# A change to a kernel

A Trainium2 kernel in raw Bass. Each change is traced through the code before it is run; then its result is given, and at the end why.

## The inputs

From the reference program:

~~~python
D_MODEL = 1024
BATCH = 1
SEQ = 512
DEPTH = 2
N_MIXERS = 2
N_A_LAYERS = (DEPTH + 1) // 2
N_B_LAYERS = DEPTH // 2
EPS = 1e-6
HG_HEADS = 6
HG_KDIM = 128
HG_VDIM = 128
HG_CHUNK = 64
HG_F = HG_HEADS * HG_KDIM
HG_V = HG_HEADS * HG_VDIM
MLA_HEADS = 6
MLA_Q_LORA = 384
MLA_KV_LORA = 256
MLA_NOPE = 128
MLA_ROPE = 64
MLA_QK = MLA_NOPE + MLA_ROPE
MLA_VDIM = 128
ROPE_THETA = 10000.0
Q_BLOCK = 128
MEM_LEN = 256
MEM_HEADS = 4
MEM_HDIM = 64
MEM_W = MEM_HEADS * MEM_HDIM
MIX_W = 768
OUT_W = MIX_W + MEM_W
HG_IN_W = 2 * HG_F + 2 * HG_V + MEM_W
MLA_IN_W = MLA_Q_LORA + MLA_KV_LORA + MLA_ROPE + MEM_W
D_FF = 2816
CONV_W = 3
DEPTH_2 = 1
CTX_LEN = 256
GRID_W = 64
W_CONV = 512
W_FNO = 512
N_FGROUPS = 4
N_HEADS = 8
HEAD_DIM = 64
W_ATTN = N_HEADS * HEAD_DIM
WIN_H = 8
WIN_W = 16
Q_BLOCK_W = 16
K_BLOCK_W = 2 * WIN_W
N_BRANCH = 3
NEG_INF = -1e30
D_IN = 4 * W_CONV + 2 * W_FNO + 4 * W_ATTN + N_BRANCH * D_MODEL
KV_LO = 4 * W_CONV + 2 * W_FNO + W_ATTN
def setup_inputs(seed=0):
    out = dict(first_inputs(seed))
    for name, value in second_inputs(seed + 1).items():
        if name != "x":
            out[name + "_2"] = value
    return out
def setup_inputs(seed=0):
    import zlib
    import numpy as np
    out = dict(_drawn_inputs(seed))
    spreads = {}
    factors = {'mix_norm_g': 3.416,
     'ffn_norm_g': 2.847,
     'mem_norm_g': 8.0,
     'mem_q_norm_g': 8.0,
     'mem_k_norm_g': 8.0,
     'conv_b': 2.941,
     'hg_lb_logits': 2.729,
     'hg_out_norm_g': 4.768,
     'mla_qa_norm_g': 8.0,
     'mla_kva_norm_g': 8.0,
     'mla_q_norm_g': 8.0,
     'mla_k_norm_g': 8.0,
     'ctx_2': 8.0,
     'c_ctx_2': 3.944,
     'norm_g_2': 5.454,
     'b_ada_2': 8.0,
     'b_in_2': 8.0,
     'b_conv_2': 64.0,
     'rpb_2': 200.0,
     'w_br_c_2': 2.769}
    for name, (base, spread) in spreads.items():
        noise = np.random.default_rng([zlib.crc32(name.encode()), seed]).standard_normal(out[name].shape)
        drawn = base * np.exp(spread * noise) if base else spread * noise
        out[name] = __import__('jax').numpy.asarray(drawn.astype(out[name].dtype))
    for name, factor in factors.items():
        out[name] = (out[name] * factor).astype(out[name].dtype)
    return out
~~~

## The kernel

This version passes the check below. Parts that the changes do not touch are left out, as marked.

~~~python
from contextlib import ExitStack
import numpy as np
import concourse.bass as bass
from concourse import mybir
from concourse.alu_op_type import AluOpType as ALU
F32, F32R, U32, I32 = mybir.dt.float32, mybir.dt.float32r, mybir.dt.uint32, mybir.dt.int32
ACT = mybir.ActivationFunctionType
AX = mybir.AxisListType.X
P, T, D, KC = 128, 512, 1024, 8
NMEM = 256
FF = 2816
FC = FF // P
HH = 6
# ... lines 14 to 21 left out
S_O0 = S_Z0B + 7
S_U0 = S_O0 + 4
S_D0 = S_U0 + 22
S_Z1 = S_D0 + 16
S_UQ = S_Z1 + 4
S_UKV = S_UQ + 3
S_O1 = S_UKV + 3
S_U1 = S_O1 + 4
S_D1 = S_U1 + 22
# ... lines 31 to 47 left out
for _name, _c in VEC:
    VOFF[_name] = _n
# ... lines 50 to 56 stand in the diff
    _n += _c
NC = _n
NC0 = COFF["b64"]
TWO_PI = 2 * np.pi
# ... lines 61 to 64 left out
class Chain:
    def __init__(self, eng, sem):
        self.eng, self.sem, self.n = eng, sem, 0
    def __call__(self, ins):
        self.n += 1
        ins.then_inc(self.sem, 1)
        self.eng.wait_ge(self.sem, self.n)
def build(nc, dr, out):
    KB = 1024
    base = 16512
    RAW, WHI, WLO, HR, XT, CONST, SCR, WORK = (base + KB * k for k in (0, 16, 32, 48, 80, 96, 106, 118))
    def at(name, off, shape, dt=F32):
        return nc.alloc_sbuf_tensor_at(name, shape, dt, offset=off)
# ... lines 78 to 80 left out
    hh = at("hh", HR, [P, KC, T], F32R)
    hl = at("hl", HR + 16 * KB, [P, KC, T], F32R)
    xT = at("xT", XT, [P, KC, T])
    con = at("con", CONST, [P, NC])
# ... lines 85 to 91 stand in the diff
    sqacc, rstd = scr[:, 0, :], scr[:, 1, :]
    tb = [scr[:, 2, :], scr[:, 3, :]]
    def w(name, kb, shape, dt=F32):
        return at(name, WORK + int(kb * KB), shape, dt)
# ... lines 96 to 104 left out
    hq, hk, hb, hgate = (w(n, k, [P, HH, T]) for n, k in (("hq", 0), ("hk", 12), ("hb", 24), ("hgate", 36)))
    hv = w("hv", 48, [P, 4, HH * P])
    hA = w("hA", 60, [P, HH, T])
    qm0 = w("qm0", 72, [P, 2, T])
    km0 = w("km0", 84, [P, 2, NMEM])
# ... lines 110 to 115 stand in the diff
    z1 = w("z1", 0, [P, 8, T])
    mqn, mqr, mkn, mkr = (w("mqn", 16, [P, HH, T]), w("mqr", 28, [P, 3, T]), w("mkn", 34, [P, HH, T]),
                          w("mkr", 46, [P, 3, T]))
    mv = w("mv", 52, [P, 4, HH * P])
    cosT, sinT = w("cosT", 64, [P, T]), w("sinT", 66, [P, T])
# ... lines 121 to 126 stand in the diff
    wq, wk, wcz, wvr = (w(n, k, [P, 4, T]) for n, k in (("wq", 0), ("wk", 8), ("wcz", 16), ("wvr", 24)))
    vtok = w("vtok", 32, [P, 8, T])
# ... lines 129 to 154 left out
    ps = nc.alloc_psum_tensor("ps", [P, 8, T], F32)
    def cc(name, a=0, n=None):
        return con[:, COFF[name] + a:COFF[name] + a + (n or dict(CON)[name])]
    def vv(name, j=0, n=1):
        return vec[:, VOFF[name] + j:VOFF[name] + j + n]
# ... lines 160 to 166 left out
    with ExitStack() as ctx:
        def sem(name):
            return ctx.enter_context(nc.semaphore(name))
        raw_ready = [sem("raw_ready0"), sem("raw_ready1")]
        hi_ready, lo_ready = sem("hi_ready"), sem("lo_ready")
        used = sem("used")
        emptied = sem("emptied")
        x_in, v_in, c_in, k_in, m_in = (sem(n) for n in ("x_in", "v_in", "c_in", "k_in", "m_in"))
# ... lines 175 to 180 stand in the diff
        f_acc, f_tap, f_conv, f_silu, f_g, f_hi, f_lo = (sem(n) for n in ("f_acc", "f_tap", "f_conv", "f_silu", "f_g", "f_hi", "f_lo"))
        g_act, g_dve = sem("g_act"), sem("g_dve")
        lv_k, lv_q, lv_t, lv_mm, lv_cp = (sem(n) for n in ("lv_k", "lv_q", "lv_t", "lv_mm", "lv_cp"))
        st_tr, st_tc, st_kv, st_s = (sem(n) for n in ("st_tr", "st_tc", "st_kv", "st_s"))
        ho_mm, ho_cp = sem("ho_mm"), sem("ho_cp")
        ada_in = [sem(f"ada_in{i}") for i in range(3)]
        ada_used, ada_cs, ada_row, ada_t, mod_ready = (sem(n) for n in ("ada_used", "ada_cs", "ada_row", "ada_t", "mod_ready"))
        sc_ready, mx_ready, ex_ready, pn_ready, tp_ready, pt_ready, pv_done, o_read = (
            sem(n) for n in ("sc_ready", "mx_ready", "ex_ready", "pn_ready", "tp_ready", "pt_ready", "pv_done", "o_read"))
        bm_ready, ctx_used = sem("bm_ready"), sem("ctx_used")
        w_sc, w_mx, w_ex, w_pn, w_tp, w_pt, w_pv, w_o = (
            sem(n) for n in ("w_sc", "w_mx", "w_ex", "w_pn", "w_tp", "w_pt", "w_pv", "w_o"))
        pos_in, rp_d, rp_a, rot_mm, rot_rd, kq_ready = (sem(n) for n in ("pos_in", "rp_d", "rp_a", "rot_mm", "rot_rd", "kq_ready"))
        q_act = sem("q_act")
        ctx_in, b_in, dft_in = sem("ctx_in"), sem("b_in"), sem("dft_in")
        vt_c, vt_tr, vt_ev = sem("vt_c"), sem("vt_tr"), sem("vt_ev")
        df_mm, df_ev, df_w = sem("df_mm"), sem("df_ev"), sem("df_w")
        half_used, half_taken = sem("half_used"), sem("half_taken")
        y_tr, y_ev, out_done = sem("y_tr"), sem("y_ev"), sem("out_done")
        block = ctx.enter_context(nc.Block())
# ... lines 201 to 212 stand in the diff
        Q_BF = Q_BA + 4
        Q_M2 = Q_BF + 4
        A_M0, A_MLA, A_M1 = 0, 16, 40
        G_M0, G_MLA, G_M1 = 0, 2, 8
# ... lines 217 to 240 left out
        def _(sp):
# ... lines 242 to 247 left out
            def load_many(s0, n, dram):
                wd = dram.shape[2]
                i0 = 0
# ... lines 251 to 253 left out
                with sp.Fori(0, (n - i0) // 2) as i:
                    for u in range(2):
                        s = s0 + i0 + u
                        src = dram[bass.ds(2 * i + (i0 + u), 1), :, :].rearrange("a p n -> (a p) n")
                        sp.wait_ge(lo_ready, 2 * i + (s - 1))
# ... lines 259 to 268 left out
        def _(pe):
            mm = nc.tensor.matmul
            def three(o, wsl, asl, K, moving_w=False):
                for k in range(K):
                    for n, (a, b) in enumerate(((0, 0), (0, 1), (1, 0))):
                        l, r = (wsl(a, k), asl(b, k)) if not moving_w else (asl(b, k), wsl(a, k))
                        last = mm(o, l, r, start=(k == 0 and n == 0), stop=(k == K - 1 and n == 2))
                return last
            def wv(par, cols, width=256, off=0, n=P):
# ... lines 278 to 297 stand in the diff
                        body((S + 1) % 2).then_inc(used, 1)
                        i0 = 2
                elif i0:
                    pe.wait_ge(lo_ready, S + 1)
                    body(S % 2).then_inc(used, 1)
                m = (n - i0) // 2
                if m == 0:
                    return
                if m == 1:
                    for u in range(2):
                        s = S + i0 + u
                        pe.wait_ge(emptied, max(s - lead, S - 1 if early else S))
                        pe.wait_ge(lo_ready, s + 1)
                        body(s % 2).then_inc(used, 1)
                    return
                with pe.Fori(0, m) as i:
                    for u in range(2):
                        s = S + i0 + u
                        pe.wait_ge(emptied, 2 * i + (s - lead))
                        pe.wait_ge(lo_ready, 2 * i + (s + 1))
                        body(s % 2).then_inc(used, 1)
            def plain(par, act=None, K=8):
                a = act or hv_()
                for b in range(2):
                    last = three(ps[:, 2 * par + b, :], wv(par, 256, off=b * P), a, K)
                return last
# ... lines 324 to 339 left out
            def norm_sum(n):
                pe.wait_ge(sq_added, 8 * n + 7)
# ... lines 342 to 354 stand in the diff
            def mid_slot(s):
                if s > 1:
                    pe.wait_ge(emptied, s - 1)
                pe.wait_ge(lo_ready, s + 1)
                plain(s % 2).then_inc(used, 1)
# ... lines 360 to 371 left out
            mm(ps[:, 4, 0:NMEM], cc("ones"), msq[:, 2, :], start=True, stop=True).then_inc(sum_ready, 1)
# ... lines 373 to 476 left out
            def attention(kind, U0, G0, scores, pv, ready=None):
                us = units(kind)
                for n in range(len(us) + 3):
                    if n < len(us):
                        u = U0 + n
                        if n == 0 and ready:
                            ready()
                        if u >= 3:
                            pe.wait_ge(ex_ready, u - 2)
                        scores(n, 4 + u % 3).then_inc(sc_ready, 1)
                    if 2 <= n < len(us) + 2:
                        u = U0 + n - 2
                        pe.wait_ge(pn_ready, u + 1)
                        if u >= 2:
                            pe.wait_ge(pt_ready, u - 1)
                        b = (7, 3)[u % 2]
                        for j in range(us[n - 2][0]):
                            last = nc.tensor.transpose(ps[:, b, j * P:(j + 1) * P], prs[kind][:, u % 3, j * P:(j + 1) * P], cc("ident"))
                        last.then_inc(tp_ready, 1)
                    if n >= 3 and us[n - 3][2]:
                        g = G0 + us[n - 3][1]
                        pe.wait_ge(pt_ready, U0 + n - 2)
                        if g >= 2:
                            pe.wait_ge(*OREAD[g - 2])
                        pv(us[n - 3][1], g % 2).then_inc(pv_done, 1)
            OREAD = [(t_ready, q + 1) for q in (*range(Q_Y0 + 6, Q_Y0 + 8), *range(Q_Y1, Q_Y1 + 8))]
            prs = {"mem": pr0, "mla": pr1}
            def mem_attention(l, q, kmm, vmm):
# ... lines 505 to 514 left out
                prs["mem"] = (pr0, pr1)[l]
                r = (H_QM0, H_QM1)[l]
# ... lines 517 to 526 stand in the diff
                        s = S_D + 2 * n
                        pe.wait_ge(emptied, 4 * i + (s - 2))
                        for hf in range(2):
                            pe.wait_ge(lo_ready, 4 * i + (s + hf + 1))
                            if n == 0 and hf == 1:
                                pe.wait_ge(f_lo, 22 * layer + 22)
                            par = (s + hf) % 2
                            for k in range(11):
                                for m, (a, b) in enumerate(((0, 0), (0, 1), (1, 0))):
                                    last = mm(ps[:, 4 + n, :], (whi, wlo)[a][:, par, k * P:(k + 1) * P],
# ... lines 537 to 545 stand in the diff
            def uq(par):
                for b in range(3):
                    last = three(ps[:, uq_bank(par, b), :], wv(par, 384, off=b * P), hv_(), 3)
                return last
            slot_loop(S_UQ, 3, uq)
            pe.wait_ge(split_done, Q_C1 + 5)
            def ukv(par):
                b0 = ukv_bank(par)
# ... lines 554 to 563 left out
            def rotate(n, x):
                if n:
                    pe.wait_ge(rot_rd, n)
                mm(ps[:, 6, :], cc("rot"), x, start=True, stop=True).then_inc(rot_mm, 1)
            pe.wait_ge(kq_ready, 1)
            pe.wait_ge(emptied, S_O1)
            rotate(0, z1[:, 5, :])
            def k_sums(h):
# ... lines 572 to 575 left out
                mm(ps[:, 4 + r % 2, :], *half(0, sqk[:])(0), start=False, stop=True).then_inc(hn_mm, HN_IN[r])
# ... lines 577 to 595 left out
            def mla_pv(h, b):
                for i in range(4):
                    t = slice(i * P, (i + 1) * P)
                    for j in range(i + 1):
                        last = mm(ps[:, b, t], mv[:, j, h * P:(h + 1) * P], pt1[h % 2][:, j, t], start=(j == 0), stop=(j == i))
# ... lines 601 to 609 stand in the diff
                    pe.wait_ge(ev, 12 + n - 1)
                for j in range(4):
# ... lines 612 to 620 left out
            pe.wait_ge(lo_ready, S_QKV + 3)
            pe.wait_ge(emptied, S_QKV + 1)
            plain(S_QKV % 2).then_inc(used, 1)
            pe.wait_ge(msq_added, 16)
            mm(ps[:, 6, 0:NMEM], cc("ones"), csq[:, 2, :], start=True, stop=True).then_inc(sum_ready, 1)
            def kv_ctx(par):
                pe.wait_ge(split_done, Q_CTX + 8)
# ... lines 628 to 631 left out
            for s in (S_QKV + 3, S_QKV + 4):
                pe.wait_ge(emptied, s - 1)
                pe.wait_ge(lo_ready, s + 1)
                plain(s % 2)
                kv_ctx(s % 2).then_inc(used, 1)
# ... lines 637 to 756 left out
        def _(pool):
# ... lines 758 to 794 left out
            def bias(p):
                cb, hp = p // 4, p % 4
                off = (0, -8, -8, -16)[cb] + 16
# ... lines 798 to 814 left out
        def _(act):
# ... lines 816 to 826 left out
            act.dma_start(mtok[:], dr["mem"].rearrange("a (t p) d -> p (a t) d", p=P)).then_inc(m_in, 16)
            load_ada(1)
            load_ada(2)
            def conv(s, i=None, step=2):
                k = 0 if i is None else i
                h = step // 2
                if s >= 2 or i is not None:
                    act.wait_ge(used, k * step + (s - 1))
                act.wait_ge(raw_ready[s % 2], k * (16 * h) + 16 * (s // 2 + 1))
                wd = DSLOT if i is None and (S_D0 <= s < S_Z1 or S_D1 <= s < S_QKV) else SLOT
                A(whi[:, s % 2, 0:wd], wraw[:, s % 2, 0:wd], ACT.Copy).then_inc(hi_ready, 1)
# ... lines 838 to 841 left out
            def hi(dst, src=None, wd=T):
                q = state["q"]
# ... lines 844 to 849 stand in the diff
                    i = 8 * n + k
                    if i >= 2:
                        act.wait_ge(sq_added, i - 1)
                    A(tb[k % 2], xT[:, k, :], ACT.Square).then_inc(sq_ready, 1)
            def rnorm(i, src, dst, scale, eps):
                act.wait_ge(sum_ready, i + 1)
                link(A(dst, src, ACT.Ln, bias=eps, scale=scale))
                A(dst, dst, ACT.Exp, scale=-0.5).then_inc(rstd_ready, 1)
            act.wait_ge(v_in, 16)
            A(cs, vv("cc", 0, 16), ACT.Silu).then_inc(ada_cs, 1)
# ... lines 860 to 899 left out
            def hn_ln(r, scale, eps):
# ... lines 901 to 904 left out
                A(rst(r), rst(r), ACT.Exp, scale=-0.5).then_inc(hn_rstd, 1)
            def hn_pipe(items):
                for n in range(len(items) + 1):
                    if n < len(items):
                        items[n][1]()
                    if n:
                        r, _, scale, eps, then = items[n - 1]
# ... lines 912 to 927 left out
            for n in range(HH):
                act.wait_ge(st_tr, n + 1)
                A(hkT[:, n, 0:3, :], ps[:, n % 2, 0:3 * P].rearrange("p (c k) -> p c k", k=P), ACT.Copy).then_inc(st_tc, 1)
            act.wait_ge(emptied, S_O0)
# ... lines 932 to 941 stand in the diff
                        u = U0 + n
                        wd = us[n][0] * P
                        act.wait_ge(mx_ready, u + 1)
                        if u >= 3:
                            act.wait_ge(tp_ready, u - 2)
                        A(prb[:, u % 3, 0:wd], ps[:, 4 + u % 3, 0:wd], ACT.Exp, bias=nmx[:, u % 4:u % 4 + 1],
                          accum_out=sm[:, u % 4:u % 4 + 1]).then_inc(ex_ready, 1)
                    if 2 <= n < len(us) + 2:
                        m = n - 2
                        u = U0 + m
                        act.wait_ge(tp_ready, u + 1)
                        w_ = pvbuf(m)
                        if w_:
# ... lines 955 to 970 stand in the diff
                    conv_upto(S + j + 1)
                    for k in (2 * j, 2 * j + 1):
                        i = 8 * n + k
                        if k == 6:
# ... lines 975 to 988 stand in the diff
                conv_upto(S + 1)
                with act.Fori(0, 11) as i:
                    for u in range(2):
                        s = S + u
                        par = s % 2
# ... lines 994 to 999 stand in the diff
                              scale=vec[:, bass.ds(2 * i + wc, 1)]).then_inc(f_acc, 1)
                        act.wait_ge(f_conv, 2 * i + (b0 + u + 1))
                        A(scr[:, 2 * u, :], scr[:, 2 * u, :], ACT.Silu).then_inc(f_silu, 1)
                        act.wait_ge(f_g, 2 * i + (b0 + u + 1))
# ... lines 1004 to 1026 stand in the diff
                A(dst[:], posf[:, j, :], ACT.Sin).then_inc(rp_a, 1)
            nc.scalar.preload_act_table_set("natural_log_exp_and_others")
            for s in range(S_Z1 + 3, S_UQ + 1):
                conv_upto(s)
            hn_sq_(H_C1, [(lambda j=j: act.wait_ge(emptied, S_Z1 + j // 2 + 1), z1[:, j, :]) for j in range(3)])
            hn_sq_(H_C1 + 1, [(lambda j=j: act.wait_ge(emptied, S_Z1 + 3), z1[:, 3 + j, :]) for j in range(2)])
# ... lines 1033 to 1041 left out
            act.wait_ge(emptied, S_O1)
            act.wait_ge(split_done, Q_C1 + 5)
# ... lines 1044 to 1053 left out
            def m_squares(j):
                act.wait_ge(hn_mm, HN_AT[H_QM1 + j - 1])
                A(sqbuf(H_QM1 + j), z1[:, 6 + j, :], ACT.Square).then_inc(hn_sq, 1)
            hn_pipe([(H_Q1 + h, lambda h=h: q_squares(h), 1.0, cc("e192"), None) for h in range(HH)] +
                    [(H_K1 + h, lambda h=h: k_squares(h), 1.0 / 192, cc("e1"), None) for h in range(HH)] +
                    [(H_QM1 + j, lambda j=j: m_squares(j), 1.0, cc("e64"), None) for j in range(2)])
            def mla_evac(m, b):
                h, i = m // 4, m % 4
# ... lines 1062 to 1074 stand in the diff
            act.wait_ge(used, S_QKV)
            act.dma_start(ctok[:], dr["ctx"].rearrange("a (t p) d -> p (a t) d", p=P)).then_inc(ctx_in, 16)
            rnorm(5, ps[:, 7, :], rstd, 1.0 / D, cc("e1"))
# ... lines 1078 to 1155 left out
            for n in range(8):
                g, q = n // 2, n % 2
                act.wait_ge(df_mm, n + 1)
                A(xc[:, 2 * q:2 * q + 2, g, :], ps[:, 4 + n % 2, :].rearrange("p (a b) -> p a b", b=256), ACT.Copy,
                  scale=1.0 / 256).then_inc(df_ev, 1)
# ... lines 1161 to 1184 left out
        def _(dve):
            V = nc.vector
            TT, TS, STT = V.tensor_tensor, V.tensor_scalar, V.scalar_tensor_tensor
# ... lines 1188 to 1196 left out
            def split(emit, dh, dl, src=None, wd=T):
                q = state["q"]
                t = (src if src is not None else tb[q % 2])[:, 0:wd]
                if q >= 2:
                    dve.wait_ge(split_done, q - 1)
                emit(t).then_inc(t_ready, 1)
                state["q"] += 1
                flush()
                state["pend"] = (q, t, dh, dl)
            def add_sq(n, k):
                i = 8 * n + k
                dve.wait_ge(sq_ready, i + 1)
                if k == 7:
                    dve.wait_ge(sq_added, i)
                    dve.sem_inc(sq_added, 1)
                elif k:
                    dve.wait_ge(sq_added, i)
                    TT(sqacc, sqacc, tb[k % 2], ALU.add).then_inc(sq_added, 1)
                else:
                    V.tensor_copy(sqacc, tb[k % 2]).then_inc(sq_added, 1)
            def add_msq(buf, n, k):
# ... lines 1218 to 1222 left out
                else:
                    V.tensor_copy(buf[:, 2, :], buf[:, k % 2, :]).then_inc(msq_added, 1)
            for n in range(8):
                dve.wait_ge(tr, n + 1)
                V.tensor_copy(xT[:, n, :], ps[:, 4 + n % 2, :]).then_inc(ev, 1)
# ... lines 1228 to 1233 stand in the diff
                    split(lambda t: STT(out=t, in0=xT[:, k, :], scalar=vv(g, k), in1=rstd, op0=ALU.mult, op1=ALU.mult),
                          hh[:, k, :], hl[:, k, :])
                flush()
            norm_h(1, "mix0")
            def empty(s):
                dve.wait_ge(used, s + 1)
            def bank(s, b):
                return ps[:, 2 * (s % 2) + b, :]
            def copy(dst, src):
                return TS(dst, src, 1.0, None, ALU.mult)
# ... lines 1244 to 1323 left out
            for k in range(8):
                for hf in range(2):
                    dve.wait_ge(lv_mm, 2 * k + hf + 1)
                    if k == 0:
# ... lines 1328 to 1332 left out
                        STT(out=q, in0=q, scalar=SC, in1=hb[:, 3 * hf:3 * hf + 3, :], op0=ALU.mult, op1=ALU.mult).then_inc(lv_q, 1)
# ... lines 1334 to 1343 left out
                    V.copy_predicated(dst, msk.unsqueeze(1).to_broadcast([P, 12, n, h]), src).then_inc(lv_cp, 1)
# ... lines 1345 to 1348 left out
            for n in range(HH):
# ... lines 1350 to 1357 left out
                    if c < 2:
                        link(ins)
# ... lines 1360 to 1366 stand in the diff
                if h >= 1:
                    hn_apply(H_HG + h - 1, [(hA[:, h - 1, :], hA[:, h - 1, :], vv("hgo"))])
# ... lines 1369 to 1376 left out
            def attention(kind, U0, G0, prb, consume):
                us = units(kind)
                for n in range(len(us) + 4):
                    if n < len(us):
                        u = U0 + n
                        wd = us[n][0] * P
                        dve.wait_ge(sc_ready, u + 1)
                        V.tensor_reduce(nmx[:, u % 4:u % 4 + 1], ps[:, 4 + u % 3, 0:wd], AX, ALU.max,
                                        negate=True).then_inc(mx_ready, 1)
                    if 1 <= n < len(us) + 1:
                        u = U0 + n - 1
                        wd = us[n - 1][0] * P
                        dve.wait_ge(ex_ready, u + 1)
                        link(V.reciprocal(rc[:, u % 4:u % 4 + 1], sm[:, u % 4:u % 4 + 1]))
                        x = prb[:, u % 3, 0:wd]
                        TS(x, x, rc[:, u % 4:u % 4 + 1], None, ALU.mult).then_inc(pn_ready, 1)
                    if n >= 4 and us[n - 4][2]:
# ... lines 1394 to 1404 stand in the diff
                dve.wait_ge(sq_ready, sq_count[s])
# ... lines 1406 to 1412 stand in the diff
                        return TT(x, x, bank(s, k % 2), ALU.add)
                    return STT(out=x, in0=bank(s, k % 2), scalar=gate(k), in1=x, op0=ALU.mult, op1=ALU.add)
                for j in range(3):
                    empty(S + j)
                    update(S + j, 2 * j)
# ... lines 1418 to 1439 stand in the diff
                        par = s % 2
# ... lines 1441 to 1446 stand in the diff
                        dve.wait_ge(f_acc, 4 * i + (n + 1))
                        tap(a, pa, 1, cw + 44 + u, f_tap)
# ... lines 1449 to 1454 left out
                        dve.wait_ge(f_silu, 2 * i + (b0 + u + 1))
                        dve.wait_ge(emptied, 2 * i + (s + 1))
                        TT(a, a, b, ALU.mult).then_inc(f_g, 1)
                        dve.wait_ge(f_hi, 2 * i + (b0 + u + 1))
# ... lines 1459 to 1477 stand in the diff
            link(TS(ang, ang, cc("inv"), None, ALU.mult))
            for j in range(2):
# ... lines 1480 to 1482 left out
                link(STT(out=r_, in0=n_, scalar=-C1, in1=ang, op0=ALU.mult, op1=ALU.add))
                link(STT(out=r_, in0=n_, scalar=-C2, in1=r_, op0=ALU.mult, op1=ALU.add))
                link(STT(out=r_, in0=n_, scalar=-C3, in1=r_, op0=ALU.mult, op1=ALU.add))
# ... lines 1486 to 1495 stand in the diff
                for j in range(nn):
                    split(lambda t: STT(out=t, in0=z1[:, c0 + j, :], scalar=vv(g, j), in1=rst(H_C1 + r), op0=ALU.mult, op1=ALU.mult),
                          hh[:, c0 + j, :], hl[:, c0 + j, :])
                flush()
                dve.wait_ge(split_done, state["q"])
# ... lines 1501 to 1503 left out
            TS(z1[:, 5, :], z1[:, 5, :], vv("knr"), None, ALU.mult).then_inc(kq_ready, 1)
# ... lines 1505 to 1510 left out
            for s in range(S_UKV, S_O1):
                p, b0 = s - S_UKV, ukv_bank(s % 2)
# ... lines 1513 to 1526 left out
            for n in range(2 * HH):
# ... lines 1528 to 1537 left out
                STT(out=x[:, h, :], in0=x[:, h, :], scalar=vv(g), in1=rst(r), op0=ALU.mult, op1=ALU.mult).then_inc(hn_done, 1)
                if n in (2, 4, 6):
# ... lines 1540 to 1551 stand in the diff
                dve.wait_ge(rstd_ready, i)
                for k in range(8):
# ... lines 1554 to 1559 left out
            def ctx_in_half(half):
                for n in (2 * half, 2 * half + 1):
                    dve.wait_ge(tr, 12 + n + 1)
                    V.tensor_copy(ctxT[:, 2 * n:2 * n + 2, :].rearrange("p a b -> p (a b)"), ps[:, 4 + n % 2, :]).then_inc(ev, 1)
# ... lines 1564 to 1747 left out
    return slots(np.concatenate([x, y], axis=2).reshape(-1, 2 * n * P), 8, 256)
# ... lines 1749 to 1752 left out
def constants():
# ... lines 1754 to 1762 left out
    c["causal"][:] = np.where(i[None, :] <= i[:, None], 0, NEG)
    for cb in range(4):
        q = cb * 16 + i % 16
# ... lines 1766 to 1772 stand in the diff
        c["lvl"][:, 64 * l:64 * l + 64] = i[:, None] // h == 2 * (t // h)[None, :]
    c["inv"][:, 0] = np.float32(10000.0) ** (-(i % 32).astype(np.float32) / np.float32(32))
    c["e1"][:], c["e64"][:], c["e192"][:] = EPS, 64 * EPS, 192 * EPS
    return np.concatenate([c[n] for n, _ in CON], axis=1)
# ... lines 1777 to 1836 left out
~~~

## The check

Each version is built for the chip and then run in the instruction-level simulator with its race detector on. The run must end, and the outputs must be finite and agree with the reference within bounds. A version can fail by a data race, a semaphore race, a deadlock, NaN or inf, wrong values, a read of memory that it has not written, or a refusal by the build. The simulator fills memory that was never written with NaN and refuses most reads of bytes that still belong to an earlier tile.

## Change 1, to the kernel above

~~~diff
--- before.py
+++ after.py
@@ -50,7 +50,7 @@
     _n += _c
 NV = _n
 CON = [("ones", 128), ("ident", 128), ("inv", 1), ("e1", 1), ("e64", 1), ("e192", 1), ("b64", 128), ("rot", 128), ("causal", 128), ("winmask", 128),
-       ("scan", 512), ("lvl", 448)]
+       ("lvl", 448)]
 COFF, _n = {}, 0
 for _name, _c in CON:
     COFF[_name] = _n
@@ -85,7 +85,8 @@
     vec = at("vec", CONST + 4 * ((NC + 7) // 8 * 8), [P, NV])
     so = CONST + 4 * ((NC + 7) // 8 * 8) + 4 * ((NV + 7) // 8 * 8)
     small = at("small", so, [P, 176])
-    assert so + 176 * 4 <= SCR, so + 176 * 4 - SCR
+    rstdn = at("rstdn", so + 176 * 4, [P, T])
+    assert so + 176 * 4 + 2 * KB <= SCR, so + 176 * 4 + 2 * KB - SCR
     scr = at("scr", SCR, [P, 4, T])
     km1 = at("km1", SCR + 8 * KB, [P, 2, NMEM])
     vm1 = at("vm1", SCR + 10 * KB, [P, 2, NMEM])
@@ -110,6 +111,7 @@
     vm0 = w("vm0", 86, [P, 2, NMEM])
     hkT = hk[:].rearrange("p h (c k) -> p h c k", k=P)
     hS = w("hS", 24, [P, 3, HH, P])
+    oh0, ol0 = w("oh0", 36, [P, KC, T], F32R), w("ol0", 60, [P, KC, T], F32R)
     gh = w("gh", 0, [P, FC, T], F32R)
     gl = w("gl", 44, [P, FC, T], F32R)
     pr0, pt0 = w("pr0", 0, [P, 3, T]), [w("pt00", 12, [P, 4, T]), w("pt01", 24, [P, 4, T])]
@@ -121,6 +123,7 @@
     pr1, pt1 = w("pr1", 68, [P, 3, T]), [w("pt10", 0, [P, 4, T]), w("pt11", 74, [P, 4, T])]
     kr0 = w("kr0", 82, [P, T])
     rtmp = w("rtmp", 84, [P, 2, T])
+    oh1, ol1 = w("oh1", 16, [P, KC, T], F32R), w("ol1", 34, [P, KC, T], F32R)
     posi = w("posi", 68, [P, T], I32)
     posf = w("posf", 70, [P, 2, T])
     sqr, sqk = w("sqr", 0, [P, 2, T]), w("sqk", 4, [P, T])
@@ -175,6 +178,7 @@
         tr, ev = sem("tr"), sem("ev")
         sq_ready, sq_added, sum_ready, rstd_ready = sem("sq_ready"), sem("sq_added"), sem("sum_ready"), sem("rstd_ready")
         msq_ready, msq_added = sem("msq_ready"), sem("msq_added")
+        nx_hi, nx_lo, f_sc = sem("nx_hi"), sem("nx_lo"), sem("f_sc")
         t_ready, thi_ready, split_done = sem("t_ready"), sem("thi_ready"), sem("split_done")
         yn_ready, hn_sq, hn_mm, hn_rstd, hn_done = (sem(n) for n in ("yn_ready", "hn_sq", "hn_mm", "hn_rstd", "hn_done"))
         ch_act, ch_dve = sem("ch_act"), sem("ch_dve")
@@ -201,12 +205,9 @@
         Q_H0 = 0
         Q_MEM = Q_H0 + 8
         Q_Y0 = Q_MEM + 16
-        Q_F0 = Q_Y0 + 8
-        Q_H1 = Q_F0 + 8
-        Q_C1 = Q_H1 + 8
+        Q_C1 = Q_Y0 + 8
         Q_Y1 = Q_C1 + 5
-        Q_F1 = Q_Y1 + 8
-        Q_H2 = Q_F1 + 8
+        Q_H2 = Q_Y1 + 8
         Q_CTX = Q_H2 + 8
         Q_BC = Q_CTX + 8
         Q_BA = Q_BC + 4
@@ -278,20 +279,31 @@
                 return lambda a, k: (whi, wlo)[a][:, par, k * cols + off:k * cols + off + n]
             def hv_(k0=0):
                 return lambda a, k: (hh, hl)[a][:, k0 + k, :]
-            def first_slot(S, q):
+            def first_slot(S, q, ready=split_done, xh=hh, xl=hl):
                 pe.wait_ge(lo_ready, S + 1)
                 for k in range(8):
-                    pe.wait_ge(split_done, q + k + 1)
+                    pe.wait_ge(ready, q + k + 1)
                     for b in range(2):
                         o, w_ = ps[:, 2 * (S % 2) + b, :], wv(S % 2, 256, off=b * P)
-                        mm(o, w_(0, k), hh[:, k, :], start=(k == 0), stop=False)
-                        mm(o, w_(0, k), hl[:, k, :], start=False, stop=False)
-                        last = mm(o, w_(1, k), hh[:, k, :], start=False, stop=(k == 7))
+                        mm(o, w_(0, k), xh[:, k, :], start=(k == 0), stop=False)
+                        mm(o, w_(0, k), xl[:, k, :], start=False, stop=False)
+                        last = mm(o, w_(1, k), xh[:, k, :], start=False, stop=(k == 7))
                 last.then_inc(used, 1)
-            def slot_loop(S, n, body, lead=1, q=None, early=False):
-                pe.wait_ge(emptied, S - 1 if early else S)
+            def raw_slot(S, nx, n, free):
+                pe.wait_ge(emptied, free)
+                first_slot(S, 8 * nx, nx_lo)
+                norm_sum(n)
+            def slot_loop(S, n, body, lead=1, q=None, early=False, raw=None):
+                if raw is None:
+                    pe.wait_ge(emptied, S - 1 if early else S)
                 i0 = n % 2
-                if q is not None:
+                if raw is not None:
+                    raw_slot(S, *raw)
+                    pe.wait_ge(emptied, S)
+                    pe.wait_ge(lo_ready, S + 2)
+                    body((S + 1) % 2).then_inc(used, 1)
+                    i0 = 2
+                elif q is not None:
                     first_slot(S, q)
                     if not i0:
                         pe.wait_ge(lo_ready, S + 2)
@@ -342,13 +354,18 @@
                 mm(ps[:, 7, :], cc("ones"), sqacc, start=True, stop=False)
                 pe.wait_ge(sq_ready, 8 * n + 8)
                 mm(ps[:, 7, :], cc("ones"), tb[1], start=False, stop=True).then_inc(sum_ready, 1)
-            def out_slots(S, q, early=False):
-                slot_loop(S, 3, plain, q=q, early=early)
+            def out_slots(S, q, early=False, xh=hh, xl=hl):
+                def body(par):
+                    return plain(par, lambda a, k: (xh, xl)[a][:, k, :])
+                pe.wait_ge(emptied, S - 1 if early else S)
+                first_slot(S, q, xh=xh, xl=xl)
+                slot_loop(S + 1, 2, body, early=early)
                 s = S + 3
                 pe.wait_ge(emptied, s - 1)
                 pe.wait_ge(lo_ready, s + 1)
                 for b in range(2):
-                    three(ps[:, 2 * (s % 2) + b, :], wv(s % 2, 256, off=b * P), hv_(), 8).then_inc((half_used, used)[b], 1)
+                    three(ps[:, 2 * (s % 2) + b, :], wv(s % 2, 256, off=b * P),
+                          lambda a, k: (xh, xl)[a][:, k, :], 8).then_inc((half_used, used)[b], 1)
             norm_sum(0)
             pe.wait_ge(ada_cs, 1)
             ada_slot(0)
@@ -517,10 +534,9 @@
                 attention("mem", (A_M0, A_M1)[l], (G_M0, G_M1)[l], scores, pv, lambda: pe.wait_ge(hn_done, r + 2))
             pts = [pt0, pt1]
             mem_attention(0, qm0, km0, vm0)
-            out_slots(S_O0, Q_Y0)
-            norm_sum(1)
-            def ffn(S_U, S_D, q, layer):
-                slot_loop(S_U, 22, plain, q=q)
+            out_slots(S_O0, Q_Y0, xh=oh0, xl=ol0)
+            def ffn(S_U, S_D, layer):
+                slot_loop(S_U, 22, plain, raw=(2 * layer, 2 * layer + 1, S_U - 1))
                 pe.wait_ge(f_lo, 22 * layer + 11)
                 with pe.Fori(0, 4) as i:
                     for n in range(2):
@@ -537,9 +553,8 @@
                                               (gh, gl)[b][:, 11 * hf + k, :],
                                               start=(hf == 0 and k == 0 and m == 0), stop=(hf == 1 and k == 10 and m == 2))
                             last.then_inc(used, 1)
-            ffn(S_U0, S_D0, Q_F0, 0)
-            norm_sum(2)
-            slot_loop(S_Z1, 4, plain, q=Q_H1)
+            ffn(S_U0, S_D0, 0)
+            slot_loop(S_Z1, 4, plain, raw=(1, 2, S_Z1 - 2))
             hn_sums(H_C1, [whole("ones")] * 3)
             hn_sums(H_C1 + 1, [whole("ones")] * 2)
             pe.wait_ge(split_done, Q_C1 + 3)
@@ -601,9 +616,8 @@
                 return last
             attention("mla", A_MLA, G_MLA, mla_scores, mla_pv, lambda: pe.wait_ge(hn_done, H_QM1 + 2))
             mem_attention(1, z1[:, 6:8, :], km1, vm1)
-            out_slots(S_O1, Q_Y1)
-            norm_sum(3)
-            ffn(S_U1, S_D1, Q_F1, 1)
+            out_slots(S_O1, Q_Y1, xh=oh1, xl=ol1)
+            ffn(S_U1, S_D1, 1)
             norm_sum(4)
             def ctx_tr(n):
                 if n >= 2:
@@ -844,6 +858,8 @@
                 act.wait_ge(t_ready, q + 1)
                 A(dst, (src if src is not None else tb[q % 2])[:, 0:wd], ACT.Copy).then_inc(thi_ready, 1)
                 state["q"] += 1
+            def hi_x(g, k):
+                A(hh[:, k, :], xT[:, k, :], ACT.Copy, scale=vv(g, k)).then_inc(nx_hi, 1)
             def squares(n, wait, ks=range(8)):
                 for k in ks:
                     wait(k)
@@ -932,10 +948,10 @@
             A(hgate[:], hgate[:], ACT.Silu).then_inc(g_act, 1)
             nc.scalar.preload_act_table_set("natural_log_exp_and_others")
             hn_pipe([(H_HG + h, lambda h=h: hn_sq_(H_HG + h, [(lambda: act.wait_ge(ho_cp, h + 1), hA[:, h, :])]), 1.0 / P, cc("e1"),
-                      (lambda h=h: hi(hh[:, h - 1, :])) if h else None) for h in range(HH)] +
+                      (lambda h=h: hi(oh0[:, h - 1, :])) if h else None) for h in range(HH)] +
                     [(H_QM0 + j, lambda j=j: hn_sq_(H_QM0 + j, [(None, qm0[:, j, :])]), 1.0, cc("e64"),
-                      None if j else lambda: hi(hh[:, 5, :])) for j in range(2)])
-            def attention(kind, U0, G0, prb, evac, pvbuf, chunk=None):
+                      None if j else lambda: hi(oh0[:, 5, :])) for j in range(2)])
+            def attention(kind, U0, G0, prb, evac, pvbuf, xh, chunk):
                 us = units(kind)
                 for n in range(len(us) + 4):
                     if n < len(us):
@@ -955,16 +971,16 @@
                             act.wait_ge(pv_done, w_)
                         dst, src = evac(m, ps[:, (7, 3)[u % 2], :])
                         A(dst, src, ACT.Copy).then_inc(pt_ready, 1)
-                    if chunk is not None and n >= 4 and us[n - 4][2]:
-                        hi(hh[:, chunk + us[n - 4][1], :])
+                    if n >= 4 and us[n - 4][2]:
+                        hi(xh[:, chunk + us[n - 4][1], :])
             def mem_att(l):
                 def evac(m, b):
                     h, tt = m // 4, m % 4
                     return (pt0, pt1)[l][h % 2][:, 0:2, tt * P:(tt + 1) * P], b[:, 0:256].rearrange("p (c t) -> p c t", t=P)
                 G = (G_M0, G_M1)[l]
-                attention("mem", (A_M0, A_M1)[l], G, (pr0, pr1)[l], evac, lambda m: G + 1 if m >= 8 else G, 6)
+                attention("mem", (A_M0, A_M1)[l], G, (pr0, pr1)[l], evac, lambda m: G + 1 if m >= 8 else G, (oh0, oh1)[l], 6)
             mem_att(0)
-            def out_proj(S, n):
+            def out_proj(S, n, g=None):
                 conv_upto(S + 1)
                 conv_upto(S + 2)
                 for j in range(4):
@@ -975,14 +991,14 @@
                             act.wait_ge(half_taken, n // 2 + 1)
                         else:
                             act.wait_ge(emptied, S + j + 1)
+                        if g:
+                            hi_x(g, k)
                         act.wait_ge(sq_added, i - 1)
                         A(tb[k % 2], xT[:, k, :], ACT.Square).then_inc(sq_ready, 1)
                 state["conv"] += S + 5 < NS
-            out_proj(S_O0, 1)
+            out_proj(S_O0, 1, "ffn0")
             nc.scalar.preload_act_table_set("natural_log_exp_and_others")
-            rnorm(2, ps[:, 7, :], rstd, 1.0 / D, cc("e1"))
-            for k in range(8):
-                hi(hh[:, k, :])
+            rnorm(2, ps[:, 7, :], rstdn[:], 1.0 / D, cc("e1"))
             def ffn_up(S, layer):
                 cw, cb = VOFF[f"cw{layer}"], VOFF[f"cb{layer}"]
                 b0 = 22 * layer
@@ -994,6 +1010,7 @@
                         conv(s + 2, i)
                         act.wait_ge(f_lo, 2 * i + b0)
                         for ab in range(2):
+                            act.wait_ge(f_sc, 4 * i + (2 * b0 + 2 * u + ab + 1))
                             col = cb + 22 * ab + u
                             wc = cw + 88 + 22 * ab + u
                             A(scr[:, 2 * u + ab, :], ps[:, 2 * par + ab, :], ACT.Identity, bias=vec[:, bass.ds(2 * i + col, 1)],
@@ -1004,23 +1021,23 @@
                         A(gh[:].rearrange("p c t -> p (c t)")[:, bass.ds((2 * i + u) * T, T)], scr[:, 2 * u, :],
                           ACT.Copy).then_inc(f_hi, 1)
                 state["conv"] = S + 24
-            def ffn_down(S, n):
+            def ffn_down(S, n, g=None):
                 for k in range(8):
                     for j in (1, 2):
                         conv_upto(S + 2 * k + j)
                     act.wait_ge(emptied, S + 2 * k + 2)
+                    if g:
+                        hi_x(g, k)
                     i = 8 * n + k
                     act.wait_ge(sq_added, i - 1)
                     A(tb[k % 2], xT[:, k, :], ACT.Square).then_inc(sq_ready, 1)
                 state["conv"] += 1
             ffn_up(S_U0, 0)
-            ffn_down(S_D0, 2)
+            ffn_down(S_D0, 2, "mix1")
             act.wait_ge(used, S_Z1)
             act.dma_start(posi[:], bass.AP(tensor=dr["pos"].tensor, offset=0, ap=[[0, P], [1, T]])).then_inc(pos_in, 16)
             nc.scalar.preload_act_table_set("natural_log_exp_and_others")
-            rnorm(3, ps[:, 7, :], rstd, 1.0 / D, cc("e1"))
-            for k in range(8):
-                hi(hh[:, k, :])
+            rnorm(3, ps[:, 7, :], rstdn[:], 1.0 / D, cc("e1"))
             conv_upto(S_Z1 + 2)
             for j, dst in enumerate((sinT, cosT)):
                 act.wait_ge(rp_d, j + 1)
@@ -1062,13 +1079,11 @@
                 n = i + 1
                 return pt1[h % 2][:, 0:n, i * P:(i + 1) * P], b[:, 0:n * P].rearrange("p (c t) -> p c t", t=P)
             act.wait_ge(hn_done, H_QM1 + 2)
-            attention("mla", A_MLA, G_MLA, pr1, mla_evac, lambda m: G_MLA + m // 4 - 1 if m >= 8 else G_MLA, 0)
+            attention("mla", A_MLA, G_MLA, pr1, mla_evac, lambda m: G_MLA + m // 4 - 1 if m >= 8 else G_MLA, oh1, 0)
             act.wait_ge(pv_done, G_MLA + 6)
             mem_att(1)
-            out_proj(S_O1, 3)
-            rnorm(4, ps[:, 7, :], rstd, 1.0 / D, cc("e1"))
-            for k in range(8):
-                hi(hh[:, k, :])
+            out_proj(S_O1, 3, "ffn1")
+            rnorm(4, ps[:, 7, :], rstdn[:], 1.0 / D, cc("e1"))
             ffn_up(S_U1, 1)
             ffn_down(S_D1, 4)
             nc.scalar.preload_act_table_set("natural_log_exp_and_others")
@@ -1228,6 +1243,10 @@
                 if n >= 1:
                     add_sq(0, n - 1)
             add_sq(0, 7)
+            def lo_x(nx, g, k):
+                dve.wait_ge(nx_hi, 8 * nx + k + 1)
+                STT(out=hl[:, k, :], in0=xT[:, k, :], scalar=vv(g, k), in1=hh[:, k, :].bitcast(F32),
+                    op0=ALU.mult, op1=ALU.subtract).then_inc(nx_lo, 1)
             def norm_h(i, g):
                 dve.wait_ge(rstd_ready, i)
                 for k in range(8):
@@ -1360,7 +1379,7 @@
                 ins.then_inc(st_s, 1)
             dve.wait_ge(g_act, 4)
             def gated(h):
-                split(lambda t: TT(t, hA[:, h, :], hgate[:, h, :], ALU.mult), hh[:, h, :], hl[:, h, :])
+                split(lambda t: TT(t, hA[:, h, :], hgate[:, h, :], ALU.mult), oh0[:, h, :], ol0[:, h, :])
             for h in range(HH):
                 dve.wait_ge(ho_mm, h + 1)
                 V.tensor_copy(hA[:, h, :], ps[:, h % 2, :]).then_inc(ho_cp, 1)
@@ -1394,11 +1413,11 @@
                         g = us[n - 4][1]
                         dve.wait_ge(pv_done, G0 + g + 1)
                         consume(g, (G0 + g) % 2)
-            def take(c):
+            def take(c, xh, xl):
                 def f(g, b):
-                    split(lambda t: copy(t, ps[:, b, :]), hh[:, c + g, :], hl[:, c + g, :])
+                    split(lambda t: copy(t, ps[:, b, :]), xh[:, c + g, :], xl[:, c + g, :])
                 return f
-            attention("mem", A_M0, G_M0, pr0, take(6))
+            attention("mem", A_M0, G_M0, pr0, take(6, oh0, ol0))
             flush()
             def round_slot(s):
                 dve.wait_ge(used, s - 1)
@@ -1406,7 +1425,11 @@
                 dve.wait_ge(raw_ready[s % 2], 16 * (s // 2 + 1))
                 V.tensor_copy(whi[:, s % 2, :], wraw[:, s % 2, :]).then_inc(hi_ready, 1)
             sq_count = {S_O0 + 5: 16, S_D0 + 17: 24, S_O1 + 5: 32, S_D1 + 17: 40}
-            def out_proj(S, n, gate=None):
+            def out_proj(S, n, gate=None, nx=None, g=None):
+                def use(k):
+                    if g:
+                        lo_x(nx, g, k)
+                    add_sq(n, k)
                 def update(s, k):
                     x = xT[:, k, :]
                     if gate is None:
@@ -1418,22 +1441,22 @@
                     update(S + j, 2 * j + 1).then_inc(emptied, 1)
                     for k in (2 * j - 2, 2 * j - 1):
                         if k >= 0:
-                            add_sq(n, k)
+                            use(k)
                 for k in (4, 5):
-                    add_sq(n, k)
+                    use(k)
                 dve.wait_ge(half_used, n // 2 + 1)
                 update(S + 3, 6).then_inc(half_taken, 1)
-                add_sq(n, 6)
+                use(6)
                 empty(S + 3)
                 update(S + 3, 7).then_inc(emptied, 1)
-                add_sq(n, 7)
+                use(7)
                 if S + 5 < NS:
                     round_slot(S + 5)
-            out_proj(S_O0, 1)
-            norm_h(3, "ffn0")
+            out_proj(S_O0, 1, nx=0, g="ffn0")
             def ffn_up(S, layer):
                 cw = VOFF[f"cw{layer}"]
                 b0 = 22 * layer
+                dve.wait_ge(rstd_ready, 2 * layer + 3)
                 with dve.Fori(0, 11) as i:
                     for u in range(2):
                         s = S + u
@@ -1441,6 +1464,9 @@
                         n = 2 * b0 + 2 * u
                         a, b = scr[:, 2 * u, :], scr[:, 2 * u + 1, :]
                         pa, pb = ps[:, 2 * par, :], ps[:, 2 * par + 1, :]
+                        dve.wait_ge(used, 2 * i + (s + 1))
+                        TT(pa, pa, rstdn[:], ALU.mult).then_inc(f_sc, 1)
+                        TT(pb, pb, rstdn[:], ALU.mult).then_inc(f_sc, 1)
                         def tap(dst, src, d, col, sm_):
                             STT(out=dst[:, d:T], in0=src[:, 0:T - d], scalar=vec[:, bass.ds(2 * i + col, 1)], in1=dst[:, d:T],
                                 op0=ALU.mult, op1=ALU.add).then_inc(sm_, 1)
@@ -1459,19 +1485,22 @@
                         sl_ = bass.ds((2 * i + u) * T, T)
                         TT(gl[:].rearrange("p c t -> p (c t)")[:, sl_], a,
                            gh[:].rearrange("p c t -> p (c t)")[:, sl_].bitcast(F32), ALU.subtract).then_inc(f_lo, 1)
-            def ffn_down(S, n):
+            def ffn_down(S, n, nx=None, g=None):
+                def use(k):
+                    if g:
+                        lo_x(nx, g, k)
+                    add_sq(n, k)
                 dve.wait_ge(f_lo, 22 * (n // 2))
                 for k in range(8):
                     empty(S + 2 * k + 1)
                     x = xT[:, k, :]
                     TT(x, x, ps[:, 4 + k % 2, :], ALU.add).then_inc(emptied, 2)
                     if k:
-                        add_sq(n, k - 1)
-                add_sq(n, 7)
+                        use(k - 1)
+                use(7)
                 round_slot(S + 17)
             ffn_up(S_U0, 0)
-            ffn_down(S_D0, 2)
-            norm_h(4, "mix1")
+            ffn_down(S_D0, 2, 1, "mix1")
             dve.wait_ge(pos_in, 16)
             link(V.tensor_copy(rtmp[:, 0, :], posi[:]))
             ang = rtmp[:, 0, :]
@@ -1486,10 +1515,11 @@
                 if j:
                     link(TS(r_, r_, float(np.pi / 2), None, ALU.add))
                 TS(r_, r_, 3.1415925, -3.1415925, ALU.min, ALU.max).then_inc(rp_d, 1)
+            dve.wait_ge(rstd_ready, 4)
             for s in range(S_Z1, S_UQ):
                 empty(s)
                 for b in range(2):
-                    last = V.tensor_copy(z1[:, 2 * (s - S_Z1) + b, :], bank(s, b))
+                    last = TT(z1[:, 2 * (s - S_Z1) + b, :], bank(s, b), rstdn[:], ALU.mult)
                 last.then_inc(emptied, 1)
             for r, (c0, nn, g) in enumerate(((0, 3, "qa"), (3, 2, "kva"))):
                 dve.wait_ge(hn_rstd, H_C1 + r + 1)
@@ -1540,12 +1570,11 @@
                     rope(mqr[:, n // 2 - 1, :], mqr[:, n // 2 - 1, :], n // 2)
             for j in range(2):
                 hn_apply(H_QM1 + j, [(z1[:, 6 + j, :], z1[:, 6 + j, :], vv("mq1"))])
-            attention("mla", A_MLA, G_MLA, pr1, take(0))
+            attention("mla", A_MLA, G_MLA, pr1, take(0, oh1, ol1))
             flush()
-            attention("mem", A_M1, G_M1, pr1, take(6))
+            attention("mem", A_M1, G_M1, pr1, take(6, oh1, ol1))
             flush()
-            out_proj(S_O1, 3)
-            norm_h(5, "ffn1")
+            out_proj(S_O1, 3, nx=2, g="ffn1")
             ffn_up(S_U1, 1)
             ffn_down(S_D1, 4)
             def norm_mod(i, src, rs, K, c, dh, dl, wd):
@@ -1766,7 +1795,6 @@
         lo = np.clip(q - 8, 0, 48)
         kc = KCS[cb] + np.arange(32)
         c["winmask"][:, cb * 32:(cb + 1) * 32] = np.where((kc >= lo[:, None]) & (kc < lo[:, None] + 16), 0, NEG)
-    c["scan"][:] = (np.arange(T) % P != 0)
     for l in range(7):
         h = 64 >> l
         t = np.arange(64)
~~~

### Trace

1. Hunks in order.
 - CON drops `scan` (512 columns).
 - `rstdn` [P,512] is added after `small`, and the assert grows by 2 KB.
 - `oh0/ol0` go at WORK+36/60 and `oh1/ol1` at WORK+16/34.
 - Semaphores `nx_hi, nx_lo, f_sc` are added. Q_F0, Q_H1 and Q_F1 go.
 - PE: `first_slot` takes operands, `raw_slot` is added, and `slot_loop`, `out_slots`, `ffn` and the z1 loop are rewired.
 - ACT: `hi_x` is added, attention chunks go to oh*, `rnorm` 2, 3, 4 write `rstdn`, three `hi` loops go, and `ffn_up` waits on `f_sc`.
 - DVE: `lo_x` is added, `gated`/`take` go to oh*/ol*, three `norm_h` calls go, PSUM is scaled by `rstdn` in `ffn_up`, and z1 evacuation multiplies.
 - constants() drops `scan`.

2. Space. Old NC = 6·128+4+512+448 = 1732, padded to 1736, or 6944 B. New NC = 1220, padded to 1224, or 4896 B. Old use is 6944+vec+704 = 7648+vec. New use is 4896+vec+704+2048 = 7648+vec. The limit is 10240 B in both, so the assert holds exactly as it did. `NC0 = COFF["b64"]` lies before the removed entry. Any reader of `cc("scan")` would sit in lines left out (1244-1323, for example); no printed line reads it.

3. Do oh0/ol0 overwrite live data? oh0 is 36..52 KB and ol0 60..76 KB. Under them lie hgate (36..48), hv (48..60), hA (60..72) and qm0 (72..76).
 - oh0[:,h] is exactly hgate[:,h]. ACT writes it after `act.wait_ge(t_ready, q + 1)`, which `TT(t, hA, hgate)` raises, so the read is over.
 - ol0[:,h] is hA[:,h]. The low part follows the high part, which follows t_ready. ACT's square of hA[:,h] precedes its rstd.
 - oh0[:,6:8] covers the start of hv, last read by PE for ho_mm, on which DVE waited for all six heads.

4. ol0[:,6] and ol0[:,7] are qm0[:,0] and qm0[:,1], the queries of the memory attention still running. Is qm0[:,0] overwritten early? There are 16 units and two groups. Group 0 ends at unit 7, so its `consume` runs at n=11 and `split` only leaves it pending. The low part is emitted by the `flush()` inside the next split, at n=19, or by the final flush. By n=15 DVE has waited `sc_ready` for unit 15, so every score matmul has read qm0. Closed by `dve.wait_ge(sc_ready, u + 1)`.

5. Layer 1. oh1 is 16..32: mqn[:,0..5] (16..28), then mqr[:,0:2]. ol1 is 34..50: mkn[:,0..5], then mkr[:,0:2]. Chunk g<6 overwrites head g's q and k after pv_done for head g, and PE issued that head's scores earlier. Chunks 6 and 7 come from memory attention, after all MLA units. That attention reads z1[:,6:8] (12..16) and km1/vm1 in the SCR area. pt10 (0..8), pr1 (68..74), pt11 (74..82) and mv (52..64) do not meet oh1/ol1. Later gh/gl writes follow `used` of the up slots, which come after the output matmuls; the Trainium skill's TensorE page states that matmuls complete in program order.

6. Split numbering. DVE drops three groups of 8 splits and ACT drops three groups of 8 `hi`. Q_C1 = Q_Y0+8 and Q_H2 = Q_Y1+8 match. The shift is 16 or 24, both even, so tb parity is kept.

7. `out_slots`. After `first_slot(S)`, `slot_loop(S+1, 2)` waits emptied S+1 (S when early). Formerly slot S+1 waited only for S. Could the stricter wait deadlock? DVE's `empty(S); update...then_inc(emptied, 1)` at j=0 needs only used S+1. No cycle. n=2 gives i0=0, m=1, slots S+1 and S+2, and then S+3 split in halves as before.

8. Pipeline of nx_hi and nx_lo. For k=0: DVE updates x0 and x1, emptied rises, ACT runs hi_x(0), squares, hi_x(1), squares. DVE at j=1 updates 2 and 3, then use(0), use(1). ACT's square k waits sq_added 8n+k-1, that is, add k-2, whose lo_x needs only nx_hi of k-2. For k=6, half_taken comes from `update(S + 3, 6)`, ahead of use(6). For k=7, emptied S+4 precedes use(7). No cycle. lo_x reads xT written on the same queue, and the nx_hi wait follows ACT's wait on emptied/half_taken, so the write is complete. Totals are 8, 16 and 24; PE waits 8·nx+k+1 with nx = 0, 1, 2.

9. hh/hl overwrites. The ffn0 hi_x runs when PE reads oh0, and hh's earlier readers are finished slots. The mix1 hi_x runs during the down slots, which read gh/gl; the up slots are done by `emptied`. ffn1's follows uq/ukv. Each is covered.

10. `raw_slot`. ffn0 is (0, 1, S_U0-1). Slot S-2 shares S's banks, and emptied S-1 covers it. `norm_sum(1)` then reads sqacc and tb[1] and writes bank 7, outside banks 0..3. Then emptied S, lo_ready S+2, body S+1; i0=2, m=10. The z1 loop is free at S_Z1-2: the down slots use banks 4 and 5, and banks 0..3 were emptied by the up slots. DVE's round_slot(S_O0+5) waits used S_U0, which needs no raw slot. The weights therefore arrive.

11. sqacc and tb share scr with ffn_up's accumulators. Could ACT overwrite scr[:,0] before norm_sum reads it? ACT waits f_sc, raised after DVE's `dve.wait_ge(rstd_ready, 2 * layer + 3)`, after rnorm, after sum_ready. Closed. rstdn is separate from scr[:,1], which ffn_up does overwrite.

12. ffn_up counts. At i=0, u=0: TT(pa), TT(pb) give f_sc 1, 2, and ACT waits 1, 2. At i=5, u=1: 4·5+2+1 = 23 and 24, after 11 earlier slots (22). The last slot reaches 44; layer 1 starts at 2·22 = 44. The tap on pa waits f_acc, behind f_sc, so the same-engine read after write is ordered. pb's tap lies in a left-out part. While DVE scales pb, ACT may read pa: banks 2par+1 and 2par differ. Each TT has one PSUM input and fp32 output, which the Trainium skill's PSUM page permits for VectorE.

13. rstdn reuse. rnorm(3) follows ACT's waits on the last f_sc, so the layer 0 readers are done; rnorm(4) follows all z1 evacuations through emptied. z1 waits rstd_ready 4, right for the fourth rnorm.

14. Values. rstd depends on the token, which is the free index of both x and the outputs, so it commutes with the matmul over D. It is applied before the conv taps and bias, and to all eight z1 chunks. `hi_x` rounds x·g and `lo_x` takes x·g minus that, so the split is right. A [P,1] scale is legal for an activation.

15. Weighing. Space is equal to the byte, counts agree, and no cycle or unordered overlap appears. The riskiest access is ol0[:,6:8] over qm0, closed by the sc_ready waits before the deferred flush. The residual doubt is an unseen use of `scan` or an unseen scratch under oh*/ol*. The forecast is a pass.

Verdict before the run: it passes the check (chance of passing: 84 in 100).

### Result

The version failed with a semaphore race.

~~~text
SemaphoreRace: Activation (I-7308) increments semaphore 102:hi_ready from 23 to 24 and is not ordered after Pool (I-6705)'s wait for it >= 23, which can be met by DVE (I-9265) (incremented it to 23) and also by this update: on hardware the wait may pass after either.
~~~

## Trying a fix

ACT's increment of `hi_ready` from 23 to 24 is not ordered behind Pool's wait for 23 or DVE's increment to 23. At one increment per slot, which is likely, DVE's is `round_slot(S_O0 + 5)`, weight slot `S_U0 + 1`, and ACT's is the first `conv(s + 2, i)` of `ffn_up`. The three `hi` loops used to wait for `t_ready` from DVE splits behind `round_slot`. Removing them left `rnorm` and `used`, which the raw slot satisfies without slot `S_U0 + 1`. The increments can therefore swap and release Pool early. ACT must wait until every conversion through `S + 1` is counted. The same slip stands in layer 1 and at `conv_upto(S_Z1 + 2)`. A wait in ACT leaves DVE's order alone.

~~~diff
--- before.py
+++ after.py
@@ -1004,4 +1004,5 @@
                 b0 = 22 * layer
                 conv_upto(S + 1)
+                act.wait_ge(hi_ready, S + 2)
                 with act.Fori(0, 11) as i:
                     for u in range(2):
@@ -1039,4 +1040,5 @@
             nc.scalar.preload_act_table_set("natural_log_exp_and_others")
             rnorm(3, ps[:, 7, :], rstdn[:], 1.0 / D, cc("e1"))
+            act.wait_ge(hi_ready, S_Z1 + 2)
             conv_upto(S_Z1 + 2)
             for j, dst in enumerate((sinT, cosT)):
~~~

The waits for `S + 2` and `S_Z1 + 2` count all earlier conversions, DVE's included, so ACT's next increment follows those that Pool counted. Both layers are covered. `round_slot` needs only squares already issued, the weights and finished slots, so no cycle arises. The count rests on one `hi_ready` increment per slot, which the 23 and 24 fit. The remaining risk is a second fault in the new normalisation path or under `oh1` and `ol1`; a pass is likely. Chance of passing: 80 in 100.

The patched version passed the check.

The pass confirms the missing order on `hi_ready`; the patched version was not run on a chip. The patch cures the fault and keeps the whole change. It gives up only the overlap of ACT's next conversion with DVE's rounding. No run tested either hunk alone, so the `S_Z1 + 2` wait and the layer 1 use are argued from the code. `conv` and `round_slot` each show one increment of `hi_ready`, but Pool's wait, `conv_upto` and the value of `S_Z0B` stand in left-out lines, so the match of count 23 to slot `S_U0 + 1` is inferred.

## Why change 1 failed

The rule that decides the case is that of a wait for at least a count on a semaphore whose increments are all 1, as on `hi_ready`: an increment which the wait did not count must be ordered after the wait, or after the increments that the wait counted. The message applies it to Pool's wait.

Before the change, `norm_h` ran on DVE after `round_slot`, so its `t_ready` carried the order to ACT. Slot S_U0 needed those splits as well.

A chip could be harmed (not run): ACT's increment could bring the count to 23 first, and Pool would pass before `whi` for slot S_U0+1 was rounded.

The trace in hindsight. Step 6 noted that "ACT drops three groups of 8 `hi`" but only recounted the split numbers. The waits that went with those blocks, `act.wait_ge(t_ready, q + 1)` and PE's `split_done` for slot S_U0, were not followed to what else they ordered, and `hi_ready` is not traced in any step.

Step 10 looked straight at the place: "DVE's round_slot(S_O0+5) waits used S_U0, which needs no raw slot". It drew from this only that the weights arrive, and did not ask what now holds ACT's next conv behind the rounding. The code is `dve.wait_ge(used, s - 1)` with s = S_O0+5 = S_U0+1, so the wait is for the count S_U0, which is met when slot S_U0-1 is done. Slot S_U0 itself gives count S_U0+1. So the rounding and the raw slot can run side by side.

Step 11's `f_sc` reasoning holds for `scr` but not for `conv(s + 2, i)`, which is issued before that wait. Step 15's "no cycle or unordered overlap appears" is false for the increments of `hi_ready`, which change 1 left unordered.

To carry over. When a change removes a block containing waits, list every semaphore incremented by more than one engine and check that each later increment is still ordered after the earlier ones that a wait counts, or after that wait itself. A wait that needs nothing from the other side rules out a deadlock there, but where the other side does not wait for this one either, the two sides can run side by side.
